# A change to a kernel

A Trainium2 kernel in raw Bass. Each change is traced through the code before it is run; then its result is given, and at the end why.

## The inputs

From the reference program:

~~~python
D_MODEL = 1024
BATCH = 1
SEQ = 256
DEPTH = 1
N_MIXERS = 4
CHUNK = 64
CONV_K = 5
PLE_DIM = 256
GDN_QK_HEADS = 8
GDN_V_HEADS = 16
GDN_HEAD_DIM = 128
GDN_KEY_WIDTH = GDN_QK_HEADS * GDN_HEAD_DIM
GDN_VAL_WIDTH = GDN_V_HEADS * GDN_HEAD_DIM
GDN_CONV_CH = 2 * GDN_KEY_WIDTH + GDN_VAL_WIDTH
GDN_IN = GDN_CONV_CH + GDN_VAL_WIDTH + 4 * GDN_V_HEADS
M2_D_INNER = 2 * D_MODEL
M2_HEAD_DIM = 64
M2_HEADS = M2_D_INNER // M2_HEAD_DIM
M2_GROUPS = 4
M2_HEADS_PER_GROUP = M2_HEADS // M2_GROUPS
M2_STATE = 128
M2_CONV_CH = M2_D_INNER + 2 * M2_GROUPS * M2_STATE
M2_IN = M2_D_INNER + M2_CONV_CH + 2 * M2_HEADS
HG_EXPAND = 128
HG_HEADS = D_MODEL // HG_EXPAND
HG_WIDTH = HG_HEADS * HG_EXPAND
HG_IN = 5 * HG_WIDTH
GLA_HEADS = 4
GLA_KEY_WIDTH = D_MODEL // 2
GLA_VAL_WIDTH = D_MODEL
GLA_K = GLA_KEY_WIDTH // GLA_HEADS
GLA_V = GLA_VAL_WIDTH // GLA_HEADS
GLA_GATE_RANK = 16
GLA_GATE_TEMP = 16.0
GLA_IN = 2 * GLA_KEY_WIDTH + 2 * GLA_VAL_WIDTH + 2 * GLA_GATE_RANK
def setup_inputs(seed=0):
    out = dict(first_inputs(seed))
    for name, value in second_inputs(seed + 1).items():
        if name != "x":
            out[name + "_2"] = value
    return out
def setup_inputs(seed=0):
    import zlib
    import numpy as np
    out = dict(_drawn_inputs(seed))
    spreads = {}
    factors = {'gdn_norm_w': 2.805,
     'moe_b_group': 8.0,
     'moe_b_router': 4.663,
     'e_norm_2': 2.729,
     'e_g_head_2': 4.725,
     'e_s_pool_2': 5.519,
     'o_norm_2': 3.845,
     'o_g_kv_2': 8.0,
     'o_g_q_2': 8.0,
     'o_g_k_2': 8.0}
    for name, (base, spread) in spreads.items():
        noise = np.random.default_rng([zlib.crc32(name.encode()), seed]).standard_normal(out[name].shape)
        drawn = base * np.exp(spread * noise) if base else spread * noise
        out[name] = jnp.asarray(drawn.astype(out[name].dtype))
    for name, factor in factors.items():
        out[name] = (out[name] * factor).astype(out[name].dtype)
    return out
~~~

## The kernel

This version passes the check below. Parts that the changes do not touch are left out, as marked.

~~~python
import numpy as np
import concourse.bass as bass
from concourse import mybir
F32 = mybir.dt.float32
ALU = mybir.AluOpType
ACT = mybir.ActivationFunctionType
AX, AXY = mybir.AxisListType.X, mybir.AxisListType.XY
P = 128
T = 256
NT = T // P
D = 1024
KT = D // P
UC = 256
QKH, VH, HD = 8, 16, 128
REP = VH // QKH
TAPS = 5
# ... lines 17 to 20 left out
CH, CD = 16, 64
IH, IDIM = 4, 64
CAP = 32
# ... lines 24 to 26 left out
OUT_BANKS = (0, 1, 3, 4)
RING = (6, 7, 8, 9, 10, 11, 12, 13, 14, 15, 16, 17, 5, 0, 1, 2, 3, 4)
SEL = 64
# ... lines 30 to 36 stand in the diff
U_GDN = 0
U_GOUT = U_GDN + 3 * QKH
U_MOE = U_GOUT + 8
# ... lines 40 to 53 left out
    def up(self):
        self.n += self.step
        return self.sem, self.step
# ... lines 57 to 65 left out
    def of(self, engine, name, step=1):
# ... lines 67 to 77 left out
def constants():
# ... lines 79 to 82 left out
    same = i // half == j // half
# ... lines 84 to 86 left out
    def level(b):
        def before(u, v):
            return (u // (2 * b) == v // (2 * b)) & ((u // b) % 2 == 0) & ((v // b) % 2 == 1)
        return np.stack([ordered(before, w) for w in (0, 0, 1, 1)], 1)
# ... lines 91 to 99 left out
    far = near + (np.log(np.maximum(dist, 1).astype(np.float32) / np.float32(near))
                  / np.float32(np.log(MAXDIST / near)) * np.float32(BUCKETS - near)).astype(np.int32)
    bucket = np.where(dist < near, dist, np.minimum(far, BUCKETS - 1))
    onehot = np.zeros((P, 2 * T))
    onehot[bucket, np.arange(2 * T)] = 1
    common = {
        "ident": eye, "ones": np.ones((P, P)), "upto_all": i <= j,
        "columns": np.tile(np.array([1e-6, 1e-5, 0.5 * -np.log(HD), 1.0, -1.0, 0, 0, 0]), (P, 1)),
        "places": np.tile(np.arange(1, CAP + 1), (P, 1)),
        "rank4": np.tile(np.arange(4, 0, -1), (P, NT)), "rank8": np.tile(np.arange(8, 0, -1), (P, NT)),
    }
    delta = {
# ... lines 112 to 118 stand in the diff
    return {"common": flat(common), "delta": flat(delta), "late": flat(late), "pool": flat({"window": window})}
def const_map(group):
    at, out = 0, {}
    for k, v in constants()[group].items():
        out[k] = (at, v.shape[1])
        at += v.shape[1]
    return out, at
class Build:
    def __init__(self, nc, ins, out):
# ... lines 128 to 132 left out
        self.ps = nc.alloc_psum_tensor("ps", [P, 8, 512], F32)
# ... lines 134 to 136 left out
        self.bias_rows = nc.dram_tensor("bias_rows", (CH, 2 * T), F32, kind="Internal").ap()
# ... lines 138 to 160 left out
    def bank(self, b, n=512, at=0):
        return self.ps[:, b, at:at + n]
    def four(self, b):
        return self.bank(b).rearrange("p (n j) -> p n j", n=4)
    def two(self, b, n=512):
# ... lines 166 to 168 left out
    def slot(self, s):
        if s < 6:
            return self.slots[:, s]
        if s < NSLOT - 2:
            at = ARENA - (NSLOT - 2 - s) * KT * UC
# ... lines 174 to 176 left out
    def flat(self, s):
        return self.slot(s).rearrange("p a b -> p (a b)")
# ... lines 179 to 183 left out
    def project(self, lhs, units, halves, emptied=None, slots=(0, 1, 2, 3)):
        M, groups, done = self.nc.tensor, 4 // halves, []
# ... lines 186 to 201 left out
        M = self.nc.tensor
# ... lines 203 to 211 left out
    def turn_scalar(self, dst, ktiles, banks, turned, kept, scale=None):
        A, n = self.nc.scalar, len(banks)
# ... lines 214 to 222 left out
    def gdn(self):
        al, g, new = self.alloc, Place(), self.signals.of
        H2, M8 = P // 2, [P, 2, 4, P // 2]
# ... lines 226 to 232 left out
        g.eg = al("eg", [P, 2, 2, 2, VH])
        g.xp = al("xp", [P, KT, T])
        g.raw = al("raw", [P, 4, T + TAPS - 1])
# ... lines 236 to 242 stand in the diff
        g.vtm = [al(f"vtm{b}", [P, 2, REP, P]) for b in range(2)]
        g.zr, g.os = (al(n, [P, 2, REP, P]) for n in ("zr", "os"))
        g.o, g.zs = ([al(f"{n}{b}", [P, 2, REP, P]) for b in range(2)] for n in ("o", "zs"))
        g.S, g.U2 = al("S", [P, 2, REP, P]), al("U2", [P, 2, REP, P])
        g.R, g.U = al("R", [P, REP, P]), al("U", [P, REP, P])
# ... lines 248 to 267 stand in the diff
            new("DVE", n) for n in ("raw_cleared", "gate_s1", "gate_abs", "gate_g", "gates_done", "qk_taps", "v_taps", "qk_convolved", "v_convolved",
                                    "squared", "unit_keys", "decay_barred", "a_made", "w_step", "w_made",
                                    "attn_made", "x_made", "state_kept", "rows_left", "queries_out", "out_summed",
# ... lines 271 to 277 stand in the diff
        self.gdn_vector(g)
        self.gdn_gpsimd(g)
    def gdn_sync(self, g):
        SP, I = self.nc.sync, self.ins
# ... lines 282 to 284 left out
        for dst, name in ((g.alog, "gdn_a_log"), (g.dtb, "gdn_dt_bias")):
            SP.dma_start(dst[:, :], I[name].rearrange("a d h -> a (d h)").to_broadcast([P, 32])).then_inc(
# ... lines 287 to 306 left out
        self.fill(3, U_GOUT + 5)
        self.fill(4, U_GOUT + 7)
    def chunks(self, a, cc):
# ... lines 310 to 317 stand in the diff
        def project_half(h, j, part):
            s, n = j // 2, j % 2
            if part == 0:
# ... lines 321 to 325 left out
                if j < 2 and h > 1:
                    M.wait_ge(*g.z_kept(2 * (h - 2) + n + 1))
                if j in (2, 3):
                    M.wait_ge(*(g.qk_kept(2 * (h + 1) + n + 1) if h + 1 < QKH else g.z_kept(2 * (h - 1) + n + 1)))
# ... lines 330 to 338 left out
            if part == 1:
                q.then_inc(*(self.multiplied[s] if n == 1 else (g.q_done, g.v0_done, g.z0_done)[s]).up())
        def decay_rows(h):
            M.wait_ge(*g.spread(h + 1))
            if h > 0:
                M.wait_ge(*(g.norm_ln(1) if h == 1 else g.v_kept(h - 1)))
# ... lines 345 to 377 stand in the diff
            for z in (1, 0):
                for x in range(2):
                    q = M.matmul(ps[hx[x], 6, (1 - z) * 256:(2 - z) * 256], g.cv[h % 3][:, z, chunk(x, cc)],
                                 g.S[:, w ^ x, :, :].rearrange("p v e -> p (v e)"), start=True, stop=True,
                                 skip_group_check=True)
            q.then_inc(*g.reads.up())
        def solve(h, n):
# ... lines 385 to 390 stand in the diff
            else:
                M.wait_ge(*g.r_made(3 * h + n))
                M.wait_ge(*g.o_made(4 * h + n))
            for v in range(REP):
                for x in range(2):
                    rhs = g.vtm[h % 2][hx[x], cc, v, :] if n == 0 else g.R[hx[x], v, :]
                    q = M.matmul(ps[hx[x], 7, v * P:(v + 1) * P], g.W[h % 3][hx[x], cc, 2 * w + v], rhs, start=True,
                                 stop=True, skip_group_check=True)
            q.then_inc(*g.us.up())
        def attend(h, n):
            cc, w = g.step[n]
            M.wait_ge(*g.u_kept(4 * h + n + 1))
            M.wait_ge(*g.u2_kept(3 * h + min(n + 1, 3)))
# ... lines 404 to 408 left out
        def add_state(h, n):
# ... lines 410 to 414 left out
            M.wait_ge(*g.k_kept(h + 1))
            M.matmul(bank(6), g.ktm[h % 2][:, cc, :], g.U2[:, :, :, :].rearrange("p x v e -> p (x v e)"), start=True,
                     stop=True).then_inc(*g.adds.up())
        def unit_sums(h):
# ... lines 419 to 422 left out
        def turn_v(h):
            M.wait_ge(*g.v_silu(h + 1))
            M.wait_ge(*(self.y_made(2 * (h - 2) + 2) if h > 1 else g.norm_ln(h + 2)))
# ... lines 426 to 428 left out
            q.then_inc(*g.v_turned.up())
        def keys(h):
            cv = g.cv[h % 3]
            M.wait_ge(*g.unit(h + 1))
            if h > 0:
                M.wait_ge(*g.y_kept(5 * h))
            for cc in range(2):
                M.transpose(bank(3, P, cc * P), cv[:, 1, tile(cc)], ident)
            for cc in range(2):
                for x in range(2):
                    kq = cv[:, :, chunk(x, cc)][:, ::-1]
                    q = M.matmul(ps[hx[x], 3, 256 + cc * P:256 + (cc + 1) * P], cv[:, 1, chunk(x, cc)], kq, start=True,
                                 stop=True, skip_group_check=True)
            q.then_inc(*g.keys.up())
        def turn_out(h):
            M.wait_ge(*g.o_scaled(h + 1))
            if h + 3 < QKH:
                M.wait_ge(*g.norm_ln(h + 4))
            else:
                M.wait_ge(*(g.v_kept(h + 2) if h + 2 <= QKH else self.y_made(2 * (QKH - 1))))
            for cc in range(2):
# ... lines 450 to 464 stand in the diff
                q = M.matmul(bank(2, 64, cc * 64), g.xp[:, k, tile(cc)], g.wab[:, k, :],
                             start=(k == 0), stop=(k == KT - 1), skip_group_check=True)
        q.then_inc(*g.gates.up())
# ... lines 468 to 473 left out
        for w in range(2):
            for x in range(2):
                for cc in range(2):
                    M.matmul(ps[hx[x], 3, (cc * 2 + w) * VH:(cc * 2 + w + 1) * VH], upto[hx[x], w ^ x],
                             g.g[hx[x], cc, w ^ x, :], start=True, stop=True, skip_group_check=True)
                    M.matmul(ps[hx[x], 4, (cc * 2 + w) * VH:(cc * 2 + w + 1) * VH], behind[hx[x], w ^ x],
                             g.g[hx[x], cc, w ^ x, :], start=True, stop=True, skip_group_check=True)
        for x in range(2):
            q = M.matmul(bank(5 + x, 64), c["ones"][hx[x], :], g.g[hx[x], :, :, :].rearrange("p a d h -> p (a d h)"),
                         start=True, stop=True, skip_group_check=True)
        q.then_inc(*g.sums.up())
        decay_rows(0)
        for j in range(2):
            for part in range(2):
# ... lines 488 to 495 stand in the diff
                level_y(h, 1)
            if step:
                solve(h - 1, 0)
            if ahead:
                decay_rows(h + 1)
            if level:
# ... lines 502 to 569 left out
            if ahead:
                keys(h + 1)
# ... lines 572 to 577 left out
            if last:
                self.out_part(2, 3)
            if step:
# ... lines 581 to 588 stand in the diff
                project_half(h + 2, 1, 1)
            if last:
                for part in range(4):
# ... lines 592 to 605 left out
    def out_part(self, cg, part):
        M, s, t = self.nc.tensor, OUT_SLOTS[0][cg], part // 2
        if part == 0:
            M.wait_ge(*self.arrived[s](self.multiplied[s].n + 1))
        if part % 2 == 0 and cg % 2 == 0:
            M.wait_ge(*self.out_free[2 * t + cg // 2])
# ... lines 612 to 617 left out
        M, s = self.nc.tensor, OUT_SLOTS[1][cg]
# ... lines 619 to 627 left out
    def gdn_scalar(self, g):
        A, bank, two, col, ps, hx = self.nc.scalar, self.bank, self.two, self.col, self.ps, g.halves
        def decay(h, cc):
# ... lines 631 to 636 left out
            q.then_inc(*g.decays.up())
        def keep_qk(h, j):
            A.wait_ge(*(g.q_done(h + 1) if j == 0 else self.multiplied[0](h + 1)))
            if h > 0:
                A.wait_ge(*g.qk_conv(2 * (h - 1) + j + 1))
            A.activation(g.raw[:, j, 2:2 + T], bank(j, T), ACT.Copy).then_inc(*g.qk_kept.up())
        def keep_vr(h, j):
            A.wait_ge(*(g.v0_done(h + 1) if j == 0 else self.multiplied[1](h + 1)))
            if h > 0:
                A.wait_ge(*g.v_conv(2 * (h - 1) + j + 1))
            A.activation(g.raw[:, 2 + j, 2:2 + T], bank(j, T), ACT.Copy).then_inc(*g.vr_kept.up())
# ... lines 648 to 655 stand in the diff
            A.activation(g.U[:, :, :], two(7, 256), ACT.Copy).then_inc(*g.u_kept.up())
            if n < 3:
                if h == 0 and n == 0:
                    A.wait_ge(*g.cleared2(1))
                for x in range(2):
                    for v in range(REP):
                        q = A.activation(g.U2[hx[x], x, v, :], ps[hx[x], 7, v * P:(v + 1) * P], ACT.Copy,
                                         scale=g.ss[hx[x], cc, w, 2 * h + v:2 * h + v + 1])
                q.then_inc(*g.u2_kept.up())
# ... lines 665 to 667 left out
        def silu_v(h):
            A.wait_ge(*g.v_conv(2 * h + 2))
            if h > 0:
                A.wait_ge(*g.v_turned(h))
# ... lines 672 to 675 left out
        def silu_z(h):
            A.wait_ge(*g.z_kept(2 * h + 2))
# ... lines 678 to 680 left out
        def unit(h):
            n = h - 3
            A.wait_ge(*g.unit_sums(h + 1))
# ... lines 684 to 686 left out
            A.activation(g.rn[:, :, :], two(2), ACT.Ln, bias=col(0)).then_inc(*g.norm_ln.up())
            if n >= 0:
                out_ln(n)
            A.wait_ge(*g.norm_ln(h + 1))
            A.activation(g.rn[:, 0], g.rn[:, 0], ACT.Exp, scale=-0.5, bias=col(2))
            A.activation(g.rn[:, 1], g.rn[:, 1], ACT.Exp, scale=-0.5).then_inc(*g.norms.up())
            if n >= 0:
                out_exp(n)
        def keep_z(h, cc):
            A.wait_ge(*(g.z0_done(h + 1) if cc == 0 else self.multiplied[2](h + 1)))
            if h > 0:
                A.wait_ge(*g.z_silu(h))
            A.activation(g.zr[:, cc], two(cc, UC), ACT.Copy).then_inc(*g.z_kept.up())
        def keep_v(h):
            A.wait_ge(*g.v_turned(h + 1))
            A.activation(g.vtm[h % 2][:, :, :, :].rearrange("p c v e -> p (c v e)"), bank(2), ACT.Copy).then_inc(
                *g.v_kept.up())
        def keep_k(h):
            A.wait_ge(*g.attn_made(h + 1))
            A.activation(g.ktm[h % 2][:, :, :], two(3, 2 * P), ACT.Copy).then_inc(*g.k_kept.up())
        def out_squares(h):
# ... lines 708 to 710 left out
            for cc in range(2):
                for v in range(REP):
                    n = 2 * cc + v
                    if n > 0 or h > 0:
                        A.wait_ge(*g.out_squares(4 * h + n))
                    A.activation(g.junk[:, :], g.o[h % 2][:, cc, v, :], ACT.Square, accum_out=g.ost[:, n:n + 1]).then_inc(
                        *g.out_squares.up())
        def out_ln(h):
            A.wait_ge(*g.out_squares(4 * h + 4))
            A.activation(g.ost[:, :], g.ost[:, :], ACT.Ln, scale=1.0 / HD, bias=col(0)).then_inc(*g.out_ln.up())
        def out_exp(h):
            A.wait_ge(*g.out_ln(h + 1))
            A.activation(g.ost[:, :], g.ost[:, :], ACT.Exp, scale=-0.5).then_inc(*g.out_norms.up())
        def keep_out(h):
            A.wait_ge(*g.o_turned(h + 1))
            src = bank(2).rearrange("p (c v x i) -> p c v x i", c=2, v=REP, x=2)
            y = self.yt[:, 2 * h:2 * h + 2, :]
# ... lines 728 to 736 stand in the diff
        A.activation(g.s2[:, :, :], g.s2[:, :, :], ACT.Exp, scale=-1.0).then_inc(*g.gate_exps.up())
        A.wait_ge(*g.gate_exps(1))
        A.activation(g.s2[:, :, :], g.s2[:, :, :], ACT.Ln, bias=1.0).then_inc(*g.gate_ln.up())
# ... lines 740 to 742 left out
        A.wait_ge(*g.sums(1))
        pair = lambda a: a.rearrange("p c w h -> p (c w h)")
        A.activation(pair(g.cum), bank(3, 64), ACT.Copy).then_inc(*g.gate_kept.up())
# ... lines 746 to 750 left out
        silu(0)
        unit(0)
        decay(0, 0)
# ... lines 754 to 760 stand in the diff
            if level:
                keep_y(h, 1)
            if step:
                keep_u(h - 1, 0)
            if h > 1:
                out_squares(h - 2)
            if level:
                keep_vr(h, 0)
                keep_y(h, 2)
            if ahead:
# ... lines 771 to 780 left out
            else:
                out_ln(h - 2)
                out_exp(h - 2)
            if level:
# ... lines 785 to 788 left out
            if ahead:
                decay(h + 1, 1)
            if level:
# ... lines 792 to 797 stand in the diff
                keep_qk(h + 2, 0)
# ... lines 799 to 805 stand in the diff
            if h + 2 < QKH:
                keep_qk(h + 2, 1)
        out_squares(QKH - 1)
        out_ln(QKH - 1)
        out_exp(QKH - 1)
        keep_out(QKH - 1)
    def gdn_vector(self, g):
        V, bank, ps, hx, c = self.nc.vector, self.bank, self.ps, g.halves, self.c
        flat = lambda a: a.rearrange("p a b i -> p (a b i)")
        by_cc = lambda a: a.rearrange("p a b i -> p a (b i)")
        eights = lambda a: a.rearrange("p a b i -> p (a b) i")
        wide = lambda n: self.c[n].unsqueeze(1).to_broadcast([P, 2, 256])
        def bars(h):
            V.wait_ge(*g.rows(h + 1))
            if h > 0:
                V.wait_ge(*g.attn_made(h))
            V.tensor_tensor(by_cc(g.dm), bank(2).rearrange("p (a n) -> p a n", a=2), wide("bars"),
                            ALU.subtract).then_inc(*g.barred.up())
        def conv(h, pair, tap):
# ... lines 825 to 829 left out
            for s in (2 * pair, 2 * pair + 1):
                src, w = g.raw[:, s, tap:tap + T], g.cw[:, h, s * TAPS + tap:s * TAPS + tap + 1]
                if tap == 0:
                    V.tensor_scalar(g.cn[:, s], src, w, None, ALU.mult).then_inc(*g.taps[pair].up())
# ... lines 834 to 837 left out
        def squares(h):
            V.wait_ge(*g.qk_silu(h + 1))
            if h > 0:
                V.wait_ge(*g.unit_sums(h))
            V.tensor_tensor(g.sq[:, :, :], g.cn[:, 0:2], g.cn[:, 0:2], ALU.mult).then_inc(*g.squared.up())
        def apply_unit(h):
            V.wait_ge(*g.norms(h + 1))
# ... lines 845 to 850 left out
        def key_product(h, z):
            kq = bank(3, 256, 256).rearrange("p (a z i) -> p a z i", a=2, z=2)
            return kq[:, :, z].unsqueeze(2).to_broadcast([P, 2, 4, 64])
        def triangles(h):
# ... lines 855 to 886 stand in the diff
            for v in range(REP):
                q = V.scalar_tensor_tensor(g.R[:, v, :], ps[:, 6, v * P:(v + 1) * P],
                                           g.neg[:, cc, w, 2 * h + v:2 * h + v + 1], g.vtm[h % 2][:, cc, v, :],
# ... lines 890 to 919 left out
        def out(h, n):
            cc, w = g.step[n]
            V.wait_ge(*g.avs(4 * h + n + 1))
            o, src = g.o[h % 2][:, cc].rearrange("p v e -> p (v e)"), bank(7, 256, 256)
            if n == 0:
                if h > 1:
                    V.wait_ge(*g.o_scaled(h - 1))
                V.tensor_copy(o, src).then_inc(*g.o_made.up())
            else:
                V.wait_ge(*g.oq_made(3 * h + n))
                V.tensor_tensor(o, o, src, ALU.add).then_inc(*g.o_made.up())
        def out_scale(h):
            V.wait_ge(*g.out_norms(h + 1))
            V.wait_ge(*g.z_silu(h + 1))
            if h > 0:
                V.wait_ge(*g.o_turned(h))
# ... lines 936 to 941 left out
        V.wait_ge(*g.gates(1))
# ... lines 943 to 951 left out
        V.scalar_tensor_tensor(g.s1[:, :, 32:64], g.s1[:, :, 32:64], 0.0, g.s2[:, :, 32:64], ALU.min,
                               ALU.subtract).then_inc(*g.gate_s1.up())
        V.wait_ge(*g.gate_s1(2))
        V.scalar_tensor_tensor(g.g[:, :, :, :].rearrange("p c d h -> p c (d h)"), g.s1[:, :, 0:32], -1.0,
                               g.alog[:, :].unsqueeze(1).to_broadcast([P, 2, 32]), ALU.mult, ALU.mult).then_inc(
# ... lines 957 to 959 left out
        V.tensor_copy(g.lb[hx[1]], lb[hx[1]][:, :, ::-1]).then_inc(*g.gate_g.up())
        V.wait_ge(*g.sums(1))
# ... lines 962 to 965 left out
        V.tensor_tensor(pair(g.bias), pair(g.lb), pair(g.cum), ALU.subtract)
# ... lines 967 to 971 left out
        bars(0)
        squares(0)
# ... lines 974 to 979 stand in the diff
                conv(h + 1, 0, 0)
                conv(h + 1, 0, 1)
                bars(h + 1)
            if level:
                update(h, 1)
            if ahead:
# ... lines 986 to 989 left out
            if ahead:
# ... lines 991 to 1012 left out
            if level:
                conv(h, 1, 2)
                update(h, 4)
# ... lines 1016 to 1018 left out
                out(h - 1, 2)
            if level:
# ... lines 1021 to 1034 stand in the diff
        by_cc = lambda a: a.rearrange("p a b i -> p a (b i)")
        def spread(h):
            if h > 0:
                G.wait_ge(*g.rows(h))
            eye = self.c["eye2"].unsqueeze(1).unsqueeze(1).to_broadcast([P, 4, 2, 64])
            G.tensor_tensor(g.D[:, :, :, :].rearrange("p a (w v) i -> p (a w) v i", w=2), eye,
                            g.cum[:, :, :, 2 * h:2 * h + 2].rearrange("p a w v -> p (a w) v").unsqueeze(3).to_broadcast(
# ... lines 1042 to 1061 stand in the diff
    def moe(self):
        al, g, new = self.alloc, Place(), self.signals.of
        self.top = 0
        NG, FT = GROUPS + EXPERTS, HID // P
        g.rows = al("rows", [P, 2, D])
# ... lines 1067 to 1123 left out
    def moe_sync(self, g):
        SP, I = self.nc.sync, self.ins
        SP.wait_ge(*self.y_made(2 * QKH))
        SP.dma_start(g.wr[:, :, :], I["w_route"]).then_inc(*g.loaded.up())
        SP.dma_start(g.br[:, :], I["b_route"].to_broadcast([P, GROUPS + EXPERTS])).then_inc(*g.loaded.up())
        for at, name in ((0, "ln_g"), (1, "ln_b")):
            SP.dma_start(g.rows[:, at], I[name][0, 0:1].to_broadcast([P, D])).then_inc(*g.loaded.up())
# ... lines 1131 to 1136 left out
        for at, name in ((0, "ln_g"), (1, "ln_b")):
            SP.dma_start(g.rows[:, at], I[name][0, 1:2].to_broadcast([P, D])).then_inc(*g.loaded.up())
# ... lines 1139 to 1143 left out
        M, bank, c = self.nc.tensor, self.bank, self.c
# ... lines 1145 to 1235 left out
    def moe_scalar(self, g):
        A = self.nc.scalar
# ... lines 1238 to 1245 left out
        A.activation(g.xg[:, 0:4], g.half(0), ACT.Copy).then_inc(*g.xg_a.up())
        for i in range(STEPS):
# ... lines 1248 to 1252 left out
            A.activation(g.swt[:, :, :], self.bank(3, T).rearrange("p (t s) -> p t s", t=NT), ACT.Copy).then_inc(
                *g.swt_kept.up())
            if i + 1 < STEPS:
                A.wait_ge(*g.gathered_a(i + 2))
                A.activation(g.xg[:, 0:4], g.half(0), ACT.Copy).then_inc(*g.xg_a.up())
            A.wait_ge(*g.h_turned(i + 1))
            A.activation(g.ht[:, :, :], self.bank(3, 2 * P, 2 * P).rearrange("p (f s) -> p f s", f=2),
                         ACT.Copy).then_inc(*g.ht_kept.up())
# ... lines 1261 to 1263 left out
            A.activation(g.og[:, 0:512], self.bank(0), ACT.Copy).then_inc(*g.og_a.up())
        A.activation(self.warm[:, 1:2], self.col(3), ACT.Ln)
    def norm_scalar(self, g, stats, ready, n):
        A, var = self.nc.scalar, stats[:, :, 13:14]
        A.wait_ge(*ready)
        A.activation(var, var, ACT.Ln, bias=self.col(1)).then_inc(*g.var_ln.up())
        A.wait_ge(*g.var_ln(n + 1))
        A.activation(var, var, ACT.Exp, scale=-0.5).then_inc(*g.var_exp.up())
    def norm_vector(self, g, row, var):
        V, st = self.nc.vector, g.stats
# ... lines 1274 to 1293 left out
    def moe_vector(self, g):
        V, c, bank, m = self.nc.vector, self.c, self.bank, g.m
# ... lines 1296 to 1322 left out
        V.tensor_tensor(e1[:, :, 0:GROUPS], gl, m[:, :, 0].unsqueeze(2).to_broadcast([P, NT, GROUPS]),
                        ALU.subtract).then_inc(*g.shifted.up())
# ... lines 1325 to 1339 left out
        V.tensor_tensor(m[:, :, 4], m[:, :, 3], m[:, :, 2], ALU.subtract).then_inc(*g.top_gap.up())
# ... lines 1341 to 1404 left out
        M, FT, bank = self.nc.tensor, HID // P, self.bank
# ... lines 1406 to 1427 left out
    def spill_scalar(self, g):
        A, FT = self.nc.scalar, HID // P
        for i in range(EXPERTS):
# ... lines 1431 to 1437 left out
            A.activation(g.hdt[:, :, :], self.bank(2).rearrange("p (f t) -> p f t", f=FT), ACT.Copy).then_inc(
                *g.spill_kept.up())
    def spill_vector(self, g):
        V = self.nc.vector
# ... lines 1442 to 1452 left out
        V = self.nc.vector
# ... lines 1454 to 1462 left out
    def embed(self):
        al, g, new = self.alloc, Place(), self.signals.of
# ... lines 1465 to 1468 left out
        g.xt_kept, g.gates = (new("ACT", n) for n in ("xt_kept", "gates_made"))
        g.gated, self.embedded = (new("DVE", n) for n in ("embedding_gated", "embedding_added"))
        SP, A, V = self.nc.sync, self.nc.scalar, self.nc.vector
# ... lines 1472 to 1482 left out
        M = self.nc.tensor
# ... lines 1484 to 1499 left out
        A = self.nc.scalar
# ... lines 1501 to 1506 left out
    def embed_vector(self, g):
        V = self.nc.vector
        for cg in range(4):
            V.wait_ge(*g.embedded)
            V.wait_ge(*g.gates(cg + 1))
# ... lines 1512 to 1516 left out
    def even(self):
        al, g, new = self.alloc, Place(), self.signals.of
# ... lines 1519 to 1556 left out
    def even_sync(self, g):
        SP, I = self.nc.sync, self.ins
# ... lines 1559 to 1566 left out
        SP.dma_start(g.bif[:, :], I["e_b_if_2"].to_broadcast([P, 2 * AH])).then_inc(*g.loaded.up())
# ... lines 1568 to 1576 left out
    def norm_rows_scalar(self, g, src, sq, width, eps):
        A, st = self.nc.scalar, g.st
# ... lines 1579 to 1582 left out
        A.activation(st[:, 0:NT], st[:, 0:NT], ACT.Ln, scale=1.0 / width, bias=self.col(eps)).then_inc(*g.st_ln.up())
        A.wait_ge(*g.st_ln.last())
        A.activation(st[:, 0:NT], st[:, 0:NT], ACT.Exp, scale=-0.5).then_inc(*g.st_exp.up())
    def even_tensor(self, g):
        M, c, bank = self.nc.tensor, self.c, self.bank
# ... lines 1588 to 1595 left out
        q.then_inc(*g.gates.up())
# ... lines 1597 to 1614 left out
        q.then_inc(*g.sums.up())
# ... lines 1616 to 1636 left out
        M.wait_ge(*g.w_made(2))
# ... lines 1638 to 1678 left out
        M, done = self.nc.tensor, []
# ... lines 1680 to 1690 left out
    def even_scalar(self, g):
        A, bank = self.nc.scalar, self.bank
# ... lines 1693 to 1698 left out
        A.activation(g.l2[:, :, :], g.l2[:, :, :], ACT.Exp, scale=-1.0).then_inc(*g.abs_exp.up())
# ... lines 1700 to 1702 left out
        for i in range(2):
            for s in range(4):
# ... lines 1705 to 1707 left out
                A.activation(g.raw[:, 2 * s:2 * s + 2, 3:3 + T], bank(s).rearrange("p (n t) -> p n t", n=2),
                             ACT.Copy).then_inc(*g.raw_kept.up())
# ... lines 1710 to 1712 left out
        for cg in range(4):
            A.wait_ge(*g.projected[cg])
            A.activation(g.pj[:, 0, :, cg * UC:(cg + 1) * UC], bank(cg).rearrange("p (t n) -> p t n", t=NT),
                         ACT.Copy).then_inc(*g.kept.up())
        A.wait_ge(*g.a_rows(1))
        for b in range(2):
            A.activation(g.arow[:, 2 * b:2 * b + 2], bank(6 + b).rearrange("p (h s) -> p h s", h=2),
                         ACT.Copy).then_inc(*g.rows_kept.up())
# ... lines 1721 to 1726 left out
        for n in range(4, 20):
# ... lines 1728 to 1731 left out
            A.activation(dst, bank(i % 4).rearrange("p (t n) -> p t n", t=NT),
                         ACT.Silu if i < 8 else ACT.Copy).then_inc(*g.kept.up())
        for b in range(3):
            A.wait_ge(*g.w_turned(b + 1))
            A.activation(g.wt[:, :, b], bank(b).rearrange("p (h j) -> p h j", h=AH), ACT.Copy).then_inc(
# ... lines 1737 to 1739 left out
        for i in range(4):
            b = i % 2
            A.wait_ge(*(g.pool_done if i == 3 else g.pooled(i + 1)))
            A.activation(g.pT[:, 2 * b:2 * b + 2], bank(b).rearrange("p (f t) -> p f t", f=2), ACT.Copy).then_inc(
                *g.p_kept.up())
        for t in range(NT):
            A.wait_ge(*g.hn_made(t + 1))
            A.wait_ge(*g.w_made(2))
# ... lines 1748 to 1754 left out
        A.activation(g.mm[:, 5], g.mm[:, 5], ACT.Ln, scale=1.0 / AD, bias=self.col(0)).then_inc(*g.h_ln.up())
# ... lines 1756 to 1759 left out
    def even_vector(self, g):
        V, c, bank = self.nc.vector, self.c, self.bank
# ... lines 1762 to 1778 left out
        for i in range(2):
# ... lines 1780 to 1782 left out
            for s in range(4):
                V.wait_ge(*g.raw_kept(4 * i + s + 1))
                for tap in range(4):
                    for n in range(2):
                        j = 2 * s + n
                        o, src = g.qk[:, 8 * i + j, :], g.raw[:, j, tap:tap + T]
# ... lines 1789 to 1801 left out
        for t in range(NT):
# ... lines 1803 to 1811 left out
            for h in range(AH):
                src = bank(4 + h // 2, T, (h % 2) * T) if t == 1 else bank(6, P, h * P)
# ... lines 1814 to 1845 left out
    def odd(self):
        al, g, new = self.alloc, Place(), self.signals.of
# ... lines 1848 to 1879 left out
        (g.xn_made, g.step, g.masked, g.squares, g.scaled, g.biased, g.maxed, g.out_made, g.added) = (
            new("DVE", n) for n in ("xn_made", "vector_step", "mask_made", "squares_made", "qk_scaled",
                                    "logits_biased", "maxima_made", "out_made", "odd_added"))
# ... lines 1883 to 1892 left out
    def odd_sync(self, g):
        SP, I = self.nc.sync, self.ins
# ... lines 1895 to 1902 left out
        for t in range(NT):
            src = bass.AP(self.bias_rows.tensor, P, [[1, P], [2 * T, CH], [1, (t + 1) * P]])
# ... lines 1905 to 1911 left out
        M, c, bank = self.nc.tensor, self.c, self.bank
# ... lines 1913 to 2016 left out
    def odd_scalar(self, g):
        A, bank = self.nc.scalar, self.bank
# ... lines 2019 to 2028 left out
        A.activation(g.wi[:, :, :], bank(6, NT * IH, T).rearrange("p (t n) -> p t n", t=NT), ACT.Copy,
                     scale=IH ** -0.5).then_inc(*g.index_kept.up())
        A.wait_ge(*g.c_done)
        A.activation(g.ck[:, :, :], self.two(4), ACT.Copy).then_inc(*g.c_kept.up())
        for t in range(NT):
# ... lines 2034 to 2037 left out
            for h in range(IH):
                q = A.activation(g.rl[:, h, 0:S], bank(g.pairs[t][h % 2], S, (h // 2) * S), ACT.Relu,
                                 scale=IDIM ** -0.5)
# ... lines 2041 to 2097 left out
        V, c, bank = self.nc.vector, self.c, self.bank
# ... lines 2099 to 2127 left out
        for n, src in ((0, g.pq[:, 0]), (1, g.kk)):
# ... lines 2129 to 2134 left out
        for n, src in ((0, g.pq[:, 0]), (1, g.kk)):
# ... lines 2136 to 2170 left out
    def odd_gpsimd(self, g):
        G = self.nc.gpsimd
# ... lines 2173 to 2183 left out
def layout(I):
    A = {}
# ... lines 2186 to 2193 left out
        heads.append(np.stack([pack_units(q)[0, 0] for q in parts]))
    cols = lambda w: pack_units(w)[0]
    halves = lambda w: pack_units(w).transpose(1, 0, 2, 3, 4).reshape(-1, P, KT, UC)
# ... lines 2197 to 2238 left out
    I = {k: np.asarray(v) for k, v in inputs.items()}
    A = layout(I)
    for k in KEEP:
        A[k] = I[k]
# ... lines 2243 to 2252 left out
    A = arrays_of(inputs)
# ... lines 2254 to 2258 left out
~~~

## The check

Each version is built for the chip and then run in the instruction-level simulator with its race detector on. The run must end, and the outputs must be finite and agree with the reference within bounds. A version can fail by a data race, a semaphore race, a deadlock, NaN or inf, wrong values, a read of memory that it has not written, or a refusal by the build. The simulator fills memory that was never written with NaN and refuses most reads of bytes that still belong to an earlier tile.

## Change 1, to the kernel above

~~~diff
--- before.py
+++ after.py
@@ -30,7 +30,7 @@
 BUCKETS, MAXDIST = 32, 128
 ALPHA = 2.0 ** 0.25
 BIG = 1e30
-LEVELS = (1, 2, 4, 8, 16, 32)
+LEVELS = (1, 2, 4, 8, 16)
 NSLOT = 18
 TAKEN = -2.0 ** 126
 ARENA = 27500
@@ -112,7 +112,8 @@
         "eye2": ci == cj, "together": same,
         "upto": np.stack([ci <= cj, ci >= cj], 1), "behind": np.stack([ci > cj, ci < cj], 1),
         "bars": np.stack([~ordered(lambda u, v: u <= v, w) for w in (0, 0, 1, 1)], 1) * BIG,
-        "levels": np.stack([level(b) for b in LEVELS], 1),
+        "eye32": (r % 32)[:, None] == np.arange(32)[None, :],
+        "levels": np.stack([level(b) for b in LEVELS], 1).reshape(P, len(LEVELS), 4, 2, 32)[r, :, :, r // 32 % 2],
     }
     late = {"late": late * BIG, "onehot": onehot}
     flat = lambda g: {k: np.ascontiguousarray(v.reshape(P, -1).astype(np.float32)) for k, v in g.items()}
@@ -236,7 +237,8 @@
         g.cn, g.vv = al("cn", [P, 4, T]), al("vv", [P, 2, T])
         g.cv = [al(f"cv{n}", [P, 2, T]) for n in range(3)]
         g.sq, g.rn = al("sq", [P, 2, T]), al("rn", [P, 2, T])
-        g.D, g.dm, g.at, g.mt, g.X, g.Y = (al(n, M8) for n in ("D", "dm", "at", "mt", "X", "Y"))
+        g.D, g.dm, g.at = (al(n, M8) for n in ("D", "dm", "at"))
+        g.ac, g.mt, g.X, g.Y, g.Wc = (al(n, [P, 2, 4, 32]) for n in ("ac", "mt", "X", "Y", "Wc"))
         g.att = [al(f"att{b}", M8) for b in range(2)]
         g.W = [al(f"W{b}", M8) for b in range(3)]
         g.ktm = [al(f"ktm{b}", [P, 2, P]) for b in range(2)]
@@ -248,20 +250,21 @@
         g.ost, g.junk = al("ost", [P, 4]), al("junk", [P, P])
         g.lvt = self.c["levels"].rearrange("p (l n) -> p l n", l=len(LEVELS))
         g.halves = (slice(0, H2), slice(H2, P))
+        g.quarters = [slice(32 * q, 32 * q + 32) for q in range(4)]
         g.step = ((0, 0), (1, 0), (1, 1), (0, 1))
         g.inputs, g.xt_in, g.common, g.constants, self.x_in = (
             new("SP", n, 16) for n in ("gate_inputs_in", "xt_in", "common_in", "delta_constants_in", "x_in"))
-        (g.gates, g.sums, g.rows, g.q_done, g.v0_done, g.z0_done, g.unit_sums, g.v_turned, g.keys, g.o_turned, g.x0,
+        (g.gates, g.sums, g.rows, g.q_done, g.v0_done, g.z0_done, g.unit_sums, g.v_turned, g.keys, g.o_turned,
          g.ys, g.zx, g.zw, g.reads, g.us, g.avs, g.adds) = (
             new("PE", n) for n in ("gates", "gate_sums", "decay_rows", "q_projected", "v0_projected", "z0_projected",
-                                   "unit_sums", "v_turned", "keys", "out_turned", "x_first", "y_product",
+                                   "unit_sums", "v_turned", "keys", "out_turned", "y_product",
                                    "zx_product", "zw_product", "state_read", "u_product", "attn_product",
                                    "state_added"))
         (g.gate_exps, g.gate_ln, g.gate_kept, g.qk_kept, g.vr_kept, g.qk_silu, g.v_silu, g.z_silu, g.norm_ln, g.norms, g.z_kept,
-         g.v_kept, g.k_kept, g.decays, g.x_kept, g.y_kept, g.u_kept, g.u2_kept, g.out_squares, g.out_ln,
+         g.v_kept, g.k_kept, g.decays, g.w_crossed, g.y_kept, g.u_kept, g.u2_kept, g.out_squares, g.out_ln,
          g.out_norms, self.y_made) = (
             new("ACT", n) for n in ("gate_exps", "gate_ln", "gate_kept", "qk_kept", "v_raw_kept", "qk_silu", "v_silu", "z_silu",
-                                    "norm_ln", "norms", "z_kept", "v_kept", "k_kept", "decays", "x_kept", "y_kept",
+                                    "norm_ln", "norms", "z_kept", "v_kept", "k_kept", "decays", "w_crossed", "y_kept",
                                     "u_kept", "u_scaled", "out_squares", "out_ln", "out_norms", "y_made"))
         (g.cleared, g.gate_s1, g.gate_abs, g.gate_g, g.gate_done, g.tap_qk, g.tap_v, g.qk_conv, g.v_conv, g.squared, g.unit, g.barred,
          g.a_made, g.w_step, g.w_made, g.attn_made, g.x_made, g.s_kept, g.r_made, g.oq_made, g.o_made, g.o_scaled) = (
@@ -271,7 +274,8 @@
                                     "out_scaled"))
         self.out_done = new("PE", "out_projected")
         g.taps = (g.tap_qk, g.tap_v)
-        g.cleared2, g.spread, g.masked = (new("POOL", n) for n in ("u2_cleared", "gates_spread", "level_masked"))
+        g.compact = new("ACT", "blocks_compact")
+        g.cleared2, g.spread, g.masked = (new("POOL", n) for n in ("u2_w_cleared", "gates_spread", "level_masked"))
         self.gdn_sync(g)
         self.gdn_tensor(g)
         self.gdn_scalar(g)
@@ -310,8 +314,7 @@
         return a.rearrange("p z (q i) -> p z q i", q=4)[:, :, cc:4 - cc:3 - 2 * cc, :]
     def gdn_tensor(self, g):
         M, c, bank, ps = self.nc.tensor, self.c, self.bank, self.ps
-        ident, hx = c["ident"], g.halves
-        eye2 = c["eye2"]
+        ident, hx, hq = c["ident"], g.halves, g.quarters
         upto, behind = (c[n].rearrange("p (d i) -> p d i", d=2) for n in ("upto", "behind"))
         chunk = lambda x, cc: slice(cc * P + x * 64, cc * P + x * 64 + 64)
         tile = lambda cc: slice(cc * P, (cc + 1) * P)
@@ -345,33 +348,44 @@
             M.matmul(bank(2), c["together"], g.D[:, :, :, :].rearrange("p a b i -> p (a b i)"), start=True,
                      stop=True).then_inc(*g.rows.up())
         def level_y(h, l):
-            M.wait_ge(*g.masked(5 * h + l))
             if l == 1:
-                M.wait_ge(*g.x_kept(h + 1))
+                M.wait_ge(*g.x_made(9 * h + 1))
                 M.wait_ge(*g.k_kept(h + 1))
             else:
-                M.wait_ge(*g.x_made(9 * h + 2 * (l - 2) + 1))
+                M.wait_ge(*g.x_made(9 * h + 2 * l - 2))
+            if l < 5:
+                M.wait_ge(*g.masked(4 * h + l))
             for m in range(8):
-                for x in range(2):
-                    q = M.matmul(ps[hx[x], 3, m * 64:m * 64 + 64], g.mt[hx[x], m // 4, m % 4], g.X[hx[x], m // 4, m % 4],
-                                 start=True, stop=True, skip_group_check=True)
+                cc, w, n = m // 4, m % 4 // 2, slice(m * 32, m * 32 + 32)
+                if l < 5:
+                    for p in hq:
+                        q = M.matmul(ps[p, 3, n], g.mt[p, cc, m % 4], g.X[p, cc, m % 4], start=True, stop=True,
+                                     skip_group_check=True)
+                else:
+                    for x in range(2):
+                        a, b = w ^ x, 1 - (w ^ x)
+                        q = M.matmul(ps[hq[2 * x + b], 3, n], g.at[hq[2 * x + a], cc, m % 4, 32 * b:32 * b + 32],
+                                     g.X[hq[2 * x + a], cc, m % 4], start=True, stop=True, skip_group_check=True)
             q.then_inc(*g.ys.up())
         def level_z(h, l):
-            W = g.W[h % 3]
             M.wait_ge(*g.y_kept(5 * h + l))
             if l > 1:
-                M.wait_ge(*g.x_made(9 * h + 2 * (l - 2) + 2))
-            if l < 5:
-                for m in range(8):
+                M.wait_ge(*g.x_made(9 * h + 2 * l - 1))
+            elif h > 0:
+                M.wait_ge(*g.w_crossed(h))
+            for m in range(8):
+                cc, w, n = m // 4, m % 4 // 2, slice(m * 32, m * 32 + 32)
+                if l < 5:
+                    for p in hq:
+                        q = M.matmul(ps[p, 4, n], g.Wc[p, cc, m % 4], g.Y[p, cc, m % 4], start=True, stop=True,
+                                     skip_group_check=True)
+                else:
                     for x in range(2):
-                        q = M.matmul(ps[hx[x], 4, m * 64:m * 64 + 64], W[hx[x], m // 4, m % 4],
-                                     g.Y[hx[x], m // 4, m % 4], start=True, stop=True, skip_group_check=True)
-                q.then_inc(*g.zx.up())
-            for m in range(8):
-                for x in range(2):
-                    q = M.matmul(ps[hx[x], 5, m * 64:m * 64 + 64], g.Y[hx[x], m // 4, m % 4],
-                                 W[hx[x], m // 4, m % 4], start=True, stop=True, skip_group_check=True)
-            q.then_inc(*g.zw.up())
+                        a, b = w ^ x, 1 - (w ^ x)
+                        q = M.matmul(ps[hq[2 * x + a], 4, n], g.Y[hq[2 * x + b], cc, m % 4],
+                                     g.W[h % 3][hq[2 * x + b], cc, m % 4, 32 * b:32 * b + 32], start=True, stop=True,
+                                     skip_group_check=True)
+            q.then_inc(*(g.zx if l < 5 else g.zw).up())
         def read_state(h, n):
             cc, w = g.step[n]
             M.wait_ge(*g.s_kept(3 * h + n))
@@ -385,6 +399,7 @@
             cc, w = g.step[n]
             if n == 0:
                 M.wait_ge(*g.x_made(9 * h + 9))
+                M.wait_ge(*g.w_crossed(h + 1))
                 M.wait_ge(*g.v_kept(h + 1))
                 if h > 0:
                     M.wait_ge(*g.o_made(4 * h))
@@ -450,15 +465,6 @@
                 for v in range(REP):
                     q = M.transpose(bank(2, P, (cc * 2 + v) * P), g.os[:, cc, v, :], ident)
             q.then_inc(*g.o_turned.up())
-        def first_x(h):
-            M.wait_ge(*g.w_made(h + 1))
-            if h > 0:
-                M.wait_ge(*g.x_made(9 * h - 2))
-            for m in range(8):
-                for x in range(2):
-                    q = M.matmul(ps[hx[x], 4, m * 64:m * 64 + 64], g.W[h % 3][hx[x], m // 4, m % 4], eye2[hx[x], :],
-                                 start=True, stop=True, skip_group_check=True)
-            q.then_inc(*g.x0.up())
         M.wait_ge(*g.inputs(5))
         for cc in range(2):
             for k in range(KT):
@@ -488,8 +494,7 @@
                 project_half(1, j, part)
         unit_sums(0)
         keys(0)
-        first_x(0)
-        self.out_free = [g.z_kept(2 * QKH - 1), g.z_kept(2 * QKH), g.y_kept(5 * QKH), g.x_made(9 * QKH)]
+        self.out_free = [g.z_kept(2 * QKH - 1), g.z_kept(2 * QKH), g.y_kept(5 * QKH), g.w_crossed(QKH)]
         for h in range(QKH + 1):
             level, step, ahead, last = h < QKH, h > 0, h + 1 < QKH, h == QKH
             if level:
@@ -581,8 +586,6 @@
                 attend(h - 1, 3)
             if h + 2 < QKH:
                 project_half(h + 2, 1, 0)
-            if ahead:
-                first_x(h + 1)
             if level:
                 turn_v(h)
             if h + 2 < QKH:
@@ -648,8 +651,31 @@
         def keep_y(h, l):
             A.wait_ge(*g.ys(5 * h + l))
             if l > 1:
-                A.wait_ge(*g.zw(5 * h + l - 1))
-            A.activation(g.Y[:, :, :, :].rearrange("p a b i -> p (a b i)"), bank(3), ACT.Copy).then_inc(*g.y_kept.up())
+                A.wait_ge(*g.zx(4 * h + l - 1))
+            elif h > 0:
+                A.wait_ge(*g.zw(h))
+            A.activation(g.Y[:, :, :, :].rearrange("p a b i -> p (a b i)"), bank(3, 256), ACT.Copy).then_inc(*g.y_kept.up())
+        def compact(h):
+            A.wait_ge(*g.a_made(h + 1))
+            if h > 0:
+                A.wait_ge(*g.masked(4 * h))
+                A.wait_ge(*g.w_step(h))
+            for n, p in enumerate(g.quarters):
+                r = n % 2
+                q = A.activation(g.ac[p].rearrange("p a b i -> p (a b) i"),
+                                 g.at[p, :, :, 32 * r:32 * r + 32].rearrange("p a b i -> p (a b) i"), ACT.Copy)
+            q.then_inc(*g.compact.up())
+        def cross(h):
+            A.wait_ge(*g.zw(h + 1))
+            if h == 0:
+                A.wait_ge(*g.cleared2(1))
+            for x in range(2):
+                for a in range(2):
+                    p, w = g.quarters[2 * x + a], a ^ x
+                    src = bank(4, 256).rearrange("p (c z i) -> p c z i", c=2, z=4)[p, :, 2 * w:2 * w + 2]
+                    q = A.activation(g.W[h % 3][p, :, 2 * w:2 * w + 2, 32 * (1 - a):32 * (2 - a)], src, ACT.Copy,
+                                     scale=-1.0)
+            q.then_inc(*g.w_crossed.up())
         def keep_u(h, n):
             cc, w = g.step[n]
             A.wait_ge(*g.us(4 * h + n + 1))
@@ -728,9 +754,6 @@
             for cc in range(2):
                 A.activation(self.chunks(y, cc), src[:, cc], ACT.Copy, scale=g.nw[:, 0:1]).then_inc(
                     *self.y_made.up())
-        def keep_x(h):
-            A.wait_ge(*g.x0(h + 1))
-            A.activation(g.X[:, :, :, :].rearrange("p a b i -> p (a b i)"), bank(4), ACT.Copy).then_inc(*g.x_kept.up())
         A.wait_ge(*g.inputs(5))
         A.activation(g.alog[:, :], g.alog[:, :], ACT.Exp)
         A.wait_ge(*g.gate_abs(1))
@@ -754,7 +777,7 @@
         decay(0, 1)
         keep_qk(1, 0)
         keep_qk(1, 1)
-        keep_x(0)
+        compact(0)
         keep_k(0)
         for h in range(QKH + 1):
             level, step, ahead = h < QKH, h > 0, h + 1 < QKH
@@ -792,6 +815,7 @@
                 keep_z(h, 1)
                 keep_y(h, 5)
                 silu_v(h)
+                cross(h)
             if h > 1:
                 keep_out(h - 2)
             if h + 2 < QKH:
@@ -799,7 +823,7 @@
             if step:
                 keep_u(h - 1, 3)
             if ahead:
-                keep_x(h + 1)
+                compact(h + 1)
                 keep_k(h + 1)
             if level:
                 keep_v(h)
@@ -855,32 +879,37 @@
             V.wait_ge(*g.keys(h + 1))
             V.wait_ge(*g.decays(2 * h + 2))
             if h > 0:
-                V.wait_ge(*g.masked(5 * h))
-            W = by_cc(g.W[h % 3])
+                V.wait_ge(*g.ys(5 * h))
             V.tensor_tensor(g.at[:, :, :, :], key_product(h, 0), g.dm[:, :, :, :], ALU.mult).then_inc(*g.a_made.up())
-            V.wait_ge(*g.a_made(h + 1))
-            V.tensor_tensor(W, by_cc(g.at), g.lvt[:, 0].unsqueeze(1).to_broadcast([P, 2, 256]), ALU.mult).then_inc(
-                *g.w_step.up())
+        def inverse_begin(h):
+            V.wait_ge(*g.compact(h + 1))
+            if h > 0:
+                V.wait_ge(*g.x_made(9 * h))
+            V.tensor_tensor(by_cc(g.Wc), by_cc(g.ac), g.lvt[:, 0].unsqueeze(1).to_broadcast([P, 2, 128]),
+                            ALU.mult).then_inc(*g.w_step.up())
             V.wait_ge(*g.w_step(h + 1))
-            V.tensor_tensor(eights(g.W[h % 3]), self.c["eye2"].unsqueeze(1).to_broadcast([P, 8, 64]), eights(g.W[h % 3]),
+            V.tensor_tensor(eights(g.Wc), self.c["eye32"].unsqueeze(1).to_broadcast([P, 8, 32]), eights(g.Wc),
                             ALU.subtract).then_inc(*g.w_made.up())
+            V.wait_ge(*g.w_made(h + 1))
+            V.transpose(flat(g.X), flat(g.Wc)).then_inc(*g.x_made.up())
         def attention(h):
             V.tensor_tensor(g.att[h % 2][:, :, :, :], key_product(h, 1), g.dm[:, :, :, :], ALU.mult).then_inc(
                 *g.attn_made.up())
         def update(h, l):
-            n = 9 * h + 2 * (l - 1)
-            W = g.W[h % 3]
-            if l < 5:
-                V.wait_ge(*g.zx(4 * h + l))
-                if l > 1:
-                    V.wait_ge(*g.x_made(n - 1))
-                V.tensor_tensor(flat(g.X), flat(g.X), bank(4), ALU.subtract).then_inc(*g.x_made.up())
-            V.wait_ge(*g.zw(5 * h + l))
-            if l > 1:
-                V.wait_ge(*g.x_made(n))
+            n = 9 * h + 2 * l - 1
+            V.wait_ge(*g.zx(4 * h + l))
+            V.wait_ge(*g.x_made(n))
+            V.tensor_tensor(flat(g.X), flat(g.X), bank(4, 256), ALU.subtract).then_inc(*g.x_made.up())
+            V.wait_ge(*g.x_made(n + 1))
+            if l < 4:
+                V.transpose(flat(g.Wc), flat(g.X)).then_inc(*g.x_made.up())
             else:
-                V.wait_ge(*g.w_made(h + 1))
-            V.tensor_tensor(flat(W), flat(W), bank(5), ALU.subtract).then_inc(*g.x_made.up())
+                if h == 0:
+                    V.wait_ge(*g.cleared2(1))
+                for q, p in enumerate(g.quarters):
+                    r = q % 2
+                    t = V.transpose(eights(g.W[h % 3])[p, :, 32 * r:32 * r + 32], eights(g.X)[p])
+                t.then_inc(*g.x_made.up())
         def left(h, n):
             cc, w = g.step[n]
             V.wait_ge(*g.reads(3 * h + n))
@@ -974,6 +1003,7 @@
         apply_unit(0)
         triangles(0)
         attention(0)
+        inverse_begin(0)
         for h in range(QKH + 1):
             level, step, ahead = h < QKH, h > 0, h + 1 < QKH
             if ahead:
@@ -1021,14 +1051,13 @@
                 conv(h, 1, 4)
             if step:
                 left(h - 1, 3)
-            if level:
-                update(h, 5)
             if ahead:
                 triangles(h + 1)
             if step:
                 out(h - 1, 3)
             if ahead:
                 attention(h + 1)
+                inverse_begin(h + 1)
         out_scale(QKH - 1)
     def gdn_gpsimd(self, g):
         G = self.nc.gpsimd
@@ -1042,20 +1071,22 @@
                                 [P, 4, 2, 64]), ALU.mult).then_inc(*g.spread.up())
         def mask(h, l):
             if l == 1:
-                G.wait_ge(*g.a_made(h + 1))
+                G.wait_ge(*g.compact(h + 1))
                 if h > 0:
-                    G.wait_ge(*g.ys(5 * h))
+                    G.wait_ge(*g.ys(5 * h - 1))
             else:
                 G.wait_ge(*g.ys(5 * h + l - 1))
-            G.tensor_tensor(by_cc(g.mt), by_cc(g.at), g.lvt[:, l].unsqueeze(1).to_broadcast([P, 2, 256]),
+            G.tensor_tensor(by_cc(g.mt), by_cc(g.ac), g.lvt[:, l].unsqueeze(1).to_broadcast([P, 2, 128]),
                             ALU.mult).then_inc(*g.masked.up())
+        for n in range(3):
+            G.memset(g.W[n][:, :, :, :], 0.0)
         G.memset(g.U2[:, :, :, :], 0.0).then_inc(*g.cleared2.up())
         G.wait_ge(*g.constants(1))
         G.wait_ge(*g.gate_kept(1))
         spread(0)
         spread(1)
         for h in range(QKH):
-            for l in range(1, 6):
+            for l in range(1, 5):
                 mask(h, l)
                 if l == 1 and h + 2 < QKH:
                     spread(h + 2)
~~~

### Trace

1. The diff, hunk by hunk.
- `LEVELS` loses 32, giving five levels.
- Constants gain `eye32` [P,32]; `levels` becomes 5×128 columns.
- `D, dm, at` stay M8. `mt, X, Y` shrink to [P,2,4,32]; `ac, Wc` are added.
- Semaphores: `x0` and `x_kept` go, `w_crossed` and `compact` come. `cleared2` also covers W.
- PE: `level_y` and `level_z` use 32-row quarters in banks 3 and 4, bank 5 is dropped, `first_x` is gone, and `solve` and `out_free` wait `w_crossed`.
- ACT: `keep_y` changes, `compact` and `cross` are new, `keep_x` is gone.
- DVE: `triangles` is split and `inverse_begin` added; `update` runs l=1..4 with transposes.
- POOL: masks run l=1..4, with three W memsets.

2. Constants. The array [128,5,4,2,32], indexed `[r, :, :, r // 32 % 2]`, puts the advanced axis first and gives [128,5,4,32]. `lvt` with l=5 then has n=128, which matches `by_cc(g.ac)`, [P,2,128]. The definition of `r` is left out; the arithmetic needs it to be the row numbers.

Space shrinks: six buffers of 512 words become three of 512 and five of 256 (2816 against 3072), and levels fall from 1536 words to 640 plus 32.

3. Algebra. The old code had X = Wᵀ, Y = mtᵀX, X -= WᵀY and W -= YᵀW. The new X update is the same with `Wc`, and `Wc` is retaken as Xᵀ. Per the Trainium skill (VectorE), the DVE transposes independent 32×32 blocks; each matrix here is exactly one such block, so this is right. `inverse_begin` starts with Wc = eye32 − ac·level0, then X = Wcᵀ. Levels 2 to 16 complete each 32×32 inverse.

Level 5, x=0, w=0: a=0, b=1. Y on quarter 1 = at[quarter 0, cols 32:64]ᵀ·X[quarter 0]; z on quarter 0 = Yᵀ·W[quarter 1, cols 32:64]. `cross` with a=0 uses w=0^0=0 and cols 32:64, scale −1. That is −W_aa·at_ab·W_bb.

x=1, w=0: a=1, b=0; row quarter 3 writes quarter 2, then row quarter 2 writes quarter 3. `cross` with x=1, a=1 has w=0 and reads quarter 3. It agrees.

4. Is anything read unwritten? At l=5 only half of each m's quarters in bank 3 is rewritten, yet `keep_y` copies all 256 columns. The rest holds level-4 data: the skill's PSUM page says `first_mm` clears bits, not data. `level_z` uses only `hq[2 * x + b]`, the fresh quarters. `cross` reads quarter 2x+a for w=a^x, which is exactly what `level_z` wrote.

`solve` reads the full 64×64 of W: diagonal from `update`, off block from `cross`, opposite block from `G.memset(g.W[n]...)`, never overwritten. The increment sits on the U2 memset only. The GPSIMD page says each core starts N+1 after finishing its share of N, and that completion needs all eight cores, so the count covers the W memsets too. DVE and ACT both wait `cleared2(1)` at h=0.

5. x_made counts: one in `inverse_begin` plus 4×2, so nine per head.
- h=0: begin gives 1; l=1 waits 1, makes 2 (X), then 3 (Wc); l=4 waits 7, makes 8, then 9 (W).
- `level_y` l=2 waits 2, l=5 waits 8. `level_z` l=2 waits 3, l=5 waits 9.
- h=7: last is 72, and `solve(7,0)` waits 72 and `w_crossed(8)`.

Others: zx four per head, zw one, ys five, masked four. `keep_y` l=5 waits zx(4h+4); l=1 waits zw(h), the last reader of Y. All agree.

6. Reuse of buffers.
- `at`: `triangles(h)` waits ys(5h), level 5 of head h−1. Could `compact` still be reading? DVE passed `compact(h)` in the previous `inverse_begin`.
- `ac`: `compact(h)` waits masked(4h) and w_step(h), both its readers.
- `mt`: mask l=1 waits ys(5h−1), level 4 of the earlier head, its last use.
- `X`: `inverse_begin(h)` follows `triangles(h)`'s ys(5h) and waits x_made(9h).
- `Wc`: each rewrite follows zx of that level.
- - `W[h % 3]`: its last readers were the solves of head h−3, finished before DVE passed that head's `avs` and ACT its `us`.

7. PSUM. Bank 3: `level_y` l=1 waits k_kept(h+1), itself behind attn_made, so the key products have been read; `keys(h)` waits y_kept(5h). Bank 4: later `level_z` waits x_made after the DVE read, and the next head waits w_crossed(h). The output projection's fourth wait moves to `w_crossed(QKH)`, bank 4's last reader.

Do different row tiles collide? Quarter q writes quarter q for l<5. At l=5 rows 0,1,2,3 write quarters 1,0,3,2, so each quarter has one row tile. Levels are separated by waits. The measured error needs the same bank × quadrant, but the AWS guide quoted there says different row tiles may not access one bank at once; on the measured rule this closes.

8. Does `cross(h)` block ACT against PE? It waits `zw(h+1)`, while `keep_u(h-1, 3)` stands later on ACT and `attend(h-1, 3)` needs it. The call `level_z(h, 5)` is left out. In the passing version `first_x(h+1)` needed w_made, hence `triangles(h+1)`, hence `update(h, 5)` and its zw, so that call must precede `first_x`. Between `attend(h-1, 3)` and `first_x` only `project_half` stands; so `level_z(h, 5)` precedes `attend`.

Could earlier PE work need ACT after `cross`? After it come `keep_out(h-2)`, `keep_qk(h+2, ·)`, `keep_u(h-1, 3)`, `compact`, `keep_k(h+1)` and `keep_v(h)`. Printed PE waits on these results belong to `attend(h-1, 3)` or later work; `project_half(h+2, 1, 0)` needs z_kept(2h+2), made by `keep_z(h, 1)` before `cross`. `silu_v` needs only DVE convolutions, which never wait on `cross`.

9. The new DVE/ACT pair: `triangles(h+1)`, `out(h-1, 3)`, `attention(h+1)`, `inverse_begin(h+1)` against `keep_u(h-1, 3)`, `compact(h+1)`, `keep_k(h+1)`. `out` needs u_kept, made before `compact`; `compact` needs a_made, made by `triangles`; `inverse_begin` needs compact; `keep_k` needs attn_made, issued before `inverse_begin`. No cycle. POOL `mask(h, 1)` needs compact, and `spread(h+2)` needs rows(h+2), which needs the older spread count h+2. It runs.

10. Operand legality. Matmul operands start at 0/32/64/96 with K=M=32; the TensorE page lists all four as tile positions, 16 tiles measured. Both operands share a quarter. DVE transposes take one SBUF input; the four into W use [32,8,32] with a row step of 64 words. Whether the builder takes that 3-D form and derives position 96 unaided is not shown by the printed lines; the Trainium skill does not say. Same-engine reads are fenced: w_made before X, x_made(n+1) before each transpose. W's last transpose carries the count, and a FIFO DVE with a drain per op covers the other three.

11. Weighing: no fault found. The riskiest new access is `solve` reading W written by three engines; `M.wait_ge(*g.w_crossed(h + 1))` with x_made(9h+9) closes it, and the zero block rests on `cleared2`. Remaining doubt lies with the builder's acceptance of the strided transpose and the start at partition 96, and with the unseen calls. The forecast is a pass.

Verdict before the run: it passes the check (chance of passing: 77 in 100).

### Result

The version passed the check. It also gave the right result on a Trainium2 chip.

## Why change 1 passed

A near version failed with a data race:

~~~text
RaceCondition: Serialization hazard (Pool instruction with Q7 core 2 reading SBUF partitions 32-47 then Pool instruction with Q7 core 0 reading SBUF partitions 32-47): the earlier instruction is Pool instruction #11 and engine Pool is only synchronized with Pool instructions through #10 when the current instruction issues; two Q7 cores both reading, or both writing, the same 16 SBUF partitions at the same time can corrupt data and hang the Pool engine (seen on trn2 hardware). Make the Pool engine wait for the earlier instruction's completion before it issues the current one.
Earlier instruction:
[cut]
~~~

From that version to this one (the hunks that bear on the fault; one other is left out):

~~~diff
--- before.py
+++ after.py
@@ -275,6 +275,6 @@
         self.out_done = new("PE", "out_projected")
         g.taps = (g.tap_qk, g.tap_v)
-        g.cleared2, g.spread, g.compact, g.masked = (
-            new("POOL", n) for n in ("u2_w_cleared", "gates_spread", "blocks_compact", "level_masked"))
+        g.compact = new("ACT", "blocks_compact")
+        g.cleared2, g.spread, g.masked = (new("POOL", n) for n in ("u2_w_cleared", "gates_spread", "level_masked"))
         self.gdn_sync(g)
         self.gdn_tensor(g)
@@ -652,6 +652,18 @@
             A.wait_ge(*g.ys(5 * h + l))
             if l > 1:
-                A.wait_ge(*g.zw(5 * h + l - 1))
+                A.wait_ge(*g.zx(4 * h + l - 1))
+            elif h > 0:
+                A.wait_ge(*g.zw(h))
             A.activation(g.Y[:, :, :, :].rearrange("p a b i -> p (a b i)"), bank(3, 256), ACT.Copy).then_inc(*g.y_kept.up())
+        def compact(h):
+            A.wait_ge(*g.a_made(h + 1))
+            if h > 0:
+                A.wait_ge(*g.masked(4 * h))
+                A.wait_ge(*g.w_step(h))
+            for n, p in enumerate(g.quarters):
+                r = n % 2
+                q = A.activation(g.ac[p].rearrange("p a b i -> p (a b) i"),
+                                 g.at[p, :, :, 32 * r:32 * r + 32].rearrange("p a b i -> p (a b) i"), ACT.Copy)
+            q.then_inc(*g.compact.up())
         def cross(h):
             A.wait_ge(*g.zw(h + 1))
@@ -766,4 +778,5 @@
         keep_qk(1, 0)
         keep_qk(1, 1)
+        compact(0)
         keep_k(0)
         for h in range(QKH + 1):
@@ -811,4 +824,5 @@
                 keep_u(h - 1, 3)
             if ahead:
+                compact(h + 1)
                 keep_k(h + 1)
             if level:
@@ -1056,14 +1070,4 @@
                             g.cum[:, :, :, 2 * h:2 * h + 2].rearrange("p a w v -> p (a w) v").unsqueeze(3).to_broadcast(
                                 [P, 4, 2, 64]), ALU.mult).then_inc(*g.spread.up())
-        def compact(h):
-            G.wait_ge(*g.a_made(h + 1))
-            if h > 0:
-                G.wait_ge(*g.masked(4 * h))
-                G.wait_ge(*g.w_step(h))
-            for q, p in enumerate(g.quarters):
-                r = q % 2
-                t = G.tensor_copy(g.ac[p].rearrange("p a b i -> p (a b) i"),
-                                  g.at[p, :, :, 32 * r:32 * r + 32].rearrange("p a b i -> p (a b) i"))
-            t.then_inc(*g.compact.up())
         def mask(h, l):
             if l == 1:
@@ -1083,5 +1087,4 @@
         spread(1)
         for h in range(QKH):
-            compact(h)
             for l in range(1, 5):
                 mask(h, l)
~~~

The likeliest place to break was the partition-quarter copies into `g.ac`. The near version issued them on Pool: `G.tensor_copy(g.ac[p]...` for `p` in `g.quarters`. The message gives the rule: two Q7 cores reading the same 16 partitions need the Pool engine to wait for the earlier instruction. In a Pool compute instruction the cores count from the operand's start partition. Core 2 on 32-47 therefore means a start at 0, and core 0 on 32-47 a start at 32. The later instruction is likely the second quarter copy and the earlier likely a `spread`; the message as printed names neither. `G.wait_ge(*g.a_made(h + 1))` waits on DVE, not on that Pool instruction.

Here `compact` is `A.activation(g.ac[p]...` on ACT, which has no Q7 cores. The printed Pool compute operands (`memset`, `spread`, `mask`) all start at partition 0, so each core keeps its own 16 partitions. `G.wait_ge(*g.compact(h + 1))` orders the masks after the copies.

The same diff mends a second fault (not run). The near version's `A.wait_ge(*g.zw(5 * h + l - 1))` wants zw(1) at h=0, l=2, but if its `level_z` stood as here (no shown hunk touches it), zw rose only at l=5, which waits on y_kept(5): a cycle. zx(4h+l-1) removes it.

The trace in hindsight. The forecast was right. Steps 5 and 9 decide it: the counts (nine x_made per head, zx four, zw one) recount correctly, and the ACT/DVE handover through `compact` has no cycle. No step asked why `compact` sits on ACT, so the Pool start-partition hazard went unexamined; step 4 treated Pool only for the memsets.

Step 10 is false at "a drain per op covers the other three": the Trainium skill warns that the DRAIN is no data-visibility fence. The FIFO queue covers them: the count sits on the last of the four transposes, so a wait on it covers the three before it on the same engine.

Step 8 is false at "`silu_v` needs only DVE convolutions": for h > 0 it also has `A.wait_ge(*g.v_turned(h))`. That count comes from `turn_v(h - 1)` in the iteration before, so no cycle follows. Step 8 also leans on left-out calls and convolution bodies; step 2 on the left-out `r`. The runs settle the strided transpose, position 96 and the row-tile question of step 7 for this version.

To carry over. When copies over partition quarters sit on Pool beside full-width Pool instructions, count the Q7 cores from each operand's start partition and look for a Pool wait between them. When a semaphore's increments per head change, recount every wait on it.
